# A change to a kernel

A Trainium2 kernel in raw Bass. Each change is traced through the code before it is run; then its result is given, and at the end why.

## The inputs

From the reference program:

~~~python
D_MODEL = 1024
BATCH = 1
SEQ = 1024
DEPTH = 1
CTX_LEN = 256
GRID_W = 64
N_MIXERS = 4
GROUP_WIDTH = D_MODEL // N_MIXERS
HEAD_DIM = 64
N_HEADS = GROUP_WIDTH // HEAD_DIM
CHUNK = 64
CONV_K = 3
GLA_GATE_RANK = 16
GLA_GATE_NORM = 16.0
RWKV_DECAY_RANK = 32
RWKV_A_RANK = 32
RWKV_G_RANK = 64
RWKV_GN_EPS = 64e-5
SSM_STATE = 128
SSM_GROUPS = 2
SSM_HPG = N_HEADS // SSM_GROUPS
SSM_XBC = GROUP_WIDTH + 2 * SSM_GROUPS * SSM_STATE
N_EXPERTS = 64
TOP_K = 8
EXPERT_DIM = 256
SHARED_DIM = 256
ROUTED_SCALE = 2.5
MOE_BLOCK = 128
RMS_EPS = 1e-6
IN_SPLITS = (
    GROUP_WIDTH, GROUP_WIDTH, GROUP_WIDTH, GROUP_WIDTH, GLA_GATE_RANK, GLA_GATE_RANK,
    GROUP_WIDTH, GROUP_WIDTH, GROUP_WIDTH, RWKV_DECAY_RANK, RWKV_DECAY_RANK, RWKV_A_RANK, RWKV_G_RANK,
    GROUP_WIDTH, SSM_XBC, N_HEADS, N_HEADS,
    3 * GROUP_WIDTH, GROUP_WIDTH, N_HEADS, N_HEADS, N_HEADS, N_HEADS,
)
IN_WIDTH = sum(IN_SPLITS)
kernel_name = "hymba_style_bidir_hybrid_moe_block"
~~~

The reference program's inputs, by name, type and shape:

~~~text
x: float32 [1, 1024, 1024]
c: float32 [1, 1024]
ctx: float32 [1, 256, 1024]
c_ctx: float32 [1024]
norm1_g: float32 [1, 1024]
norm2_g: float32 [1, 1024]
w_mod: float32 [1, 1024, 6144]
b_mod: float32 [1, 6144]
w_in: float32 [1, 1024, 4056]
w_out: float32 [1, 1024, 1024]
gla_gate_w2: float32 [1, 2, 16, 256]
gla_gate_b: float32 [1, 2, 256]
gla_norm_g: float32 [1, 256]
rwkv_w_w2: float32 [1, 2, 32, 256]
rwkv_w0: float32 [1, 2, 256]
rwkv_a_w2: float32 [1, 32, 256]
rwkv_a0: float32 [1, 256]
rwkv_g_w2: float32 [1, 64, 256]
rwkv_k_k: float32 [1, 256]
rwkv_k_a: float32 [1, 256]
rwkv_r_k: float32 [1, 4, 64]
rwkv_ln_g: float32 [1, 256]
rwkv_ln_b: float32 [1, 256]
ssm_conv_w: float32 [1, 3, 3, 768]
ssm_conv_b: float32 [1, 768]
ssm_A_log: float32 [1, 2, 4]
ssm_dt_bias: float32 [1, 2, 4]
ssm_D: float32 [1, 4]
ssm_norm_g: float32 [1, 256]
dn_conv_w: float32 [1, 3, 3, 768]
dn_A_log: float32 [1, 2, 4]
dn_dt_bias: float32 [1, 2, 4]
dn_norm_g: float32 [1, 256]
router_w: float32 [1, 1024, 64]
router_bias: float32 [1, 64]
exp_w_gate: float32 [1, 64, 1024, 256]
exp_w_up: float32 [1, 64, 1024, 256]
exp_w_down: float32 [1, 64, 256, 1024]
sh_w_gate: float32 [1, 1024, 256]
sh_w_up: float32 [1, 1024, 256]
sh_w_down: float32 [1, 256, 1024]
final_norm_g: float32 [1024]
~~~

## The kernel

This version passes the check below. Parts that the changes do not touch are left out, as marked.

~~~python
import concourse.bass as bass
from concourse import mybir
from contextlib import ExitStack
F32 = mybir.dt.float32
I32 = mybir.dt.int32
U32 = mybir.dt.uint32
ALU = mybir.AluOpType
ACT = mybir.ActivationFunctionType
AX = mybir.AxisListType
P = 128
D = 1024
KC = D // P
SEQ, CTX = 1024, 256
XT, CT = SEQ // P, CTX // P
# ... lines 15 to 17 left out
NH, HD = 4, 64
# ... lines 19 to 22 left out
NE, TOPK, ED = 64, 8, 256
SUB = 4
BR = P // SUB
NSUB = (SEQ * TOPK + NE * (BR - 1)) // BR
NBLK = -(-NSUB // (2 * SUB)) * 2
# ... lines 28 to 33 stand in the diff
C_Z, C_XBC, C_DT = 1984, 2240, 3008
D_QKV, D_Z, D_BA = 3016, 3784, 4040
class Carve:
    def __init__(self, arena, at):
        self.arena, self.at = arena, at
    def take(self, *shape):
        n = 1
        for s in shape:
            n *= s
        view = self.arena[:, self.at:self.at + n]
        self.at += n
        assert self.at <= self.arena.shape[1], ("SBUF is full", self.at)
        if len(shape) == 2:
            view = view.rearrange("p (a b) -> p a b", a=shape[0])
        elif len(shape) == 3:
            view = view.rearrange("p (a b c) -> p a b c", a=shape[0], b=shape[1])
        elif len(shape) == 4:
            view = view.rearrange("p (a b c d) -> p a b c d", a=shape[0], b=shape[1], c=shape[2])
        return view
def hold(eng, sem, value):
    eng.wait_ge(sem, value)
    if not isinstance(value, int):
        eng.nop(nofuse=True)
class Chain:
    def __init__(self, eng, sem):
        self.eng, self.sem, self.n, self.shift = eng, sem, 0, 0
# ... lines 60 to 107 left out
    for buf, op, base, cm, step, fill in (
            (k.ge, ALU.is_ge, 0, -1, 1, 0.0), (k.gt, ALU.is_gt, 0, -1, 1, 0.0),
            (k.le, ALU.is_ge, 0, 1, -1, 0.0), (k.lt, ALU.is_gt, 0, 1, -1, 0.0)):
# ... lines 111 to 123 left out
    TT = nc.gpsimd.tensor_tensor
# ... lines 125 to 141 left out
def front(nc, k, ctx, cr, x, ctx_in, c, c_ctx, w_mod, b_mod, norm1_g):
    sem = lambda n: ctx.semaphore(n)
# ... lines 144 to 147 left out
    sq, xn_ready, turned, out = (sem("squares_summed"), sem("xn_ready"), sem("x_turned"),
                                 [sem("h_written_by_act"), sem("h_written_by_dve")])
    rows_done, rows_out, cols_done, cols_out, vch = (
        sem("mod_rows_done"), sem("mod_rows_out"), sem("mod_columns_turned"), sem("mod_columns_out"), sem("front_chain"))
    W = cr.take(2, KC, D)
    X = cr.take(NT, D)
    R = cr.take(512)
    sc = cr.take(KC, 32)
    cc = cr.take(2, KC)
    bcol, gcol, modc = cr.take(6, KC), cr.take(KC), cr.take(2, KC, 2)
    ss, rs, ri, rt = (cr.take(NT) for _ in range(4))
    junk = k.hT[:, 0, 0:D]
    ps = k.ps
    wv = w_mod[0].rearrange("(p c) (s n) -> s p c n", c=KC, s=6)
    tiles = [ctx_in[0, t * P:(t + 1) * P, :] for t in range(CT)] + [x[0, t * P:(t + 1) * P, :] for t in range(XT)]
# ... lines 163 to 264 left out
        self.sc, self.cc, self.R = cr.take(KC, 32), cr.take(KC), cr.take(512)
# ... lines 266 to 298 left out
def gla(nc, k, ctx, cr, w_in, gate_w2, gate_b, norm_g, y_dram, c, w_mod, b_mod, norm2_g):
    sem = lambda n: ctx.semaphore("gla_" + n)
# ... lines 301 to 310 left out
    S, SM, tmp, tmp2 = cr.take(2, 2, 2 * HD), cr.take(2, 2, HD), cr.take(2, 2, HD), cr.take(2, 2, HD)
    glT, W2 = cr.take(TOK), cr.take(2 * GW)
    CH, DS = cr.take(4 * NT), cr.take(2 * GW)
    WG, low_end = cr.take(KC, 32), cr.at
# ... lines 315 to 317 left out
    gain = post.take(GW)
    SQ, GS, Y = (post.take(XT, GW) for _ in range(3))
    ss, rs, rt = (post.take(XT * NH) for _ in range(3))
# ... lines 321 to 325 left out
    late = LateModulation(nc, k, sem, slots, Carve(cr.arena, scans + 4 * D), (3, 4), c, w_mod)
    assert post.at <= low_end, (post.at, low_end)
    gain_in, silu, ready, written, pch = (sem("gain_loaded"), sem("silu"), sem("ready"), sem("written"),
# ... lines 329 to 345 left out
    score, update, masked, state, result, result_out, vch = (sem("scores"), sem("updates"), sem("masked"), sem("state"),
                                                             sem("result"), sem("result_out"), sem("dve_chain"))
# ... lines 348 to 359 left out
        at = GW if (g == 0 and t < CT) else 0
# ... lines 361 to 394 left out
            def gates(t):
                if t == 0:
                    pe.wait_ge(w2_in, 16 * (2 * LOW + 1))
                    pe.wait_ge(low_out, 3)
                    pe.wait_ge(ones_set, 1)
                if t >= 4:
                    pe.wait_ge(ls, t - 3)
                nc.tensor.matmul(k.ps[4 + t % 4][:, :], glT[0:ROW + 1, t * P:(t + 1) * P], W2[0:ROW + 1, :],
                                 start=True, stop=True).then_inc(z_ready, 1)
# ... lines 404 to 677 left out
def mamba(nc, k, ctx, cr, w_in, conv_w, conv_b, a_log, dt_bias, d_skip, norm_g, y_dram, c, w_mod, b_mod):
    sem = lambda n: ctx.semaphore("ssm_" + n)
    C = cr.take(6, TOK)
    T = cr.take(NT, 4 * P)
    Z = cr.take(XT, GW)
    DT, A = (cr.take(NT, 2 * NH) for _ in range(2))
# ... lines 684 to 704 left out
    late = [(CTX, 512), (CTX + 512, 512)]
# ... lines 706 to 845 left out
    cr = Carve(cr.arena, top)
# ... lines 847 to 850 left out
    S, tmp, tmp2 = cr.take(2, GW), cr.take(2, GW), cr.take(2, GW)
    cr = Carve(cr.arena, top + GW + NH + 3 * XT * GW + 3 * 2 * XT)
    slots = [cr.take(2, D) for _ in range(5)]
    late = LateModulation(nc, k, sem, slots, cr, (2, 5), c, w_mod)
# ... lines 855 to 857 left out
    sums_done, sums_out, caps, xe_ready, exps, mixed, outs, closed, s_zero, x_act, vch = (
        sem("sums_done"), sem("sums_out"), sem("caps"), sem("xe_ready"), sem("exps"), sem("mixed"), sem("outs_done"),
        sem("closed"), sem("state_zeroed"), sem("x_scaled"), sem("dve_chain"))
# ... lines 861 to 1005 left out
    cr = Carve(cr.arena, top)
    par_in, silu, ready, written, vch2 = (sem("post_loaded"), sem("post_silu"), sem("post_ready"), sem("post_written"),
                                          sem("post_chain"))
    gain, dsk = cr.take(GW), cr.take(NH)
    Y, SQ, GS = (cr.take(XT, GW) for _ in range(3))
    ss, rs, rt = (cr.take(XT * 2) for _ in range(3))
# ... lines 1012 to 1091 left out
        self.M, self.N, self.X, self.T = (cr.take(8, HD) for _ in range(4))
# ... lines 1093 to 1203 left out
        last = nc.vector.tensor_scalar(C[:, ct, lo:], U[:, ct, lo:], WC[:, 4 * n_ct + ct:4 * n_ct + ct + 1], None, ALU.mult)
# ... lines 1205 to 1221 left out
NCH = 2 * NT
def deltanet(nc, k, ctx, cr, w_in, conv_w, a_log, dt_bias, norm_g, yT_dram):
    sem = lambda n: ctx.semaphore("dn_" + n)
    hv = heads
    H = Halves(nc, k, cr)
    C, ZT = cr.take(6, TOK), cr.take(2, TOK)
    TKV = cr.take(NCH, 4, HD)
    BETA, G, TOT, LK, LQ = cr.take(NCH, 2, 2), cr.take(NCH, 2, 2), cr.take(NCH, 2, 2), cr.take(NCH, 2), cr.take(NCH, 2)
# ... lines 1230 to 1237 left out
    RAW, V, SG, SU, SW, SL = (cr.take(NCH, 4, 2) for _ in range(6))
# ... lines 1239 to 1247 left out
    taps_turned, taps_out, acc, silu, ach, vch = (sem("taps_turned"), sem("taps_out"), sem("conv_sum_done"),
                                                  sem("conv_silu_done"), sem("rates_act_chain"), sem("rates_chain"))
    sq, small, grams = sem("squares"), sem("gates_turned"), sem("norms_summed")
# ... lines 1251 to 1256 left out
    late = [(CTX, 512), (CTX + 512, 512)]
# ... lines 1258 to 1260 left out
    with nc.Block() as block:
# ... lines 1262 to 1361 left out
        def turned_to(n):
            kind, m = n // 5, n % 5
# ... lines 1364 to 1482 left out
    cr = Carve(cr.arena, keep)
# ... lines 1484 to 1490 left out
    S, t1, t2, RHS, UU, TQ = (cr.take(4, HD) for _ in range(6))
    b_row, b_gram, b_ks, b_u, b_out = k.ps[3], k.ps[4], k.ps[5], k.ps[6], k.ps[7]
    PAIRS = NT
# ... lines 1494 to 1504 left out
    FIRST = CT
    with nc.Block() as block:
        @block.tensor
        def _(pe):
            def rows(p):
# ... lines 1510 to 1588 left out
            def result(p, u):
# ... lines 1590 to 1619 left out
        def _(pool):
            TT = nc.gpsimd.tensor_tensor
            def terms(dst, cols, masks, p, done):
                for d in range(2):
                    for u in range(2):
                        c = chunk(2 * p + u, d)
# ... lines 1626 to 1646 stand in the diff
                for d in range(2):
                    for u in range(2):
                        c = chunk(2 * p + u, d)
                        x = d * 4 + u * 2
# ... lines 1651 to 1657 stand in the diff
            def gram_k(p):
                act.wait_ge(arg2, p + 1)
                nc.scalar.activation(E, E, ACT.Exp).then_inc(exp2, 1)
            def gram_q(p):
                if p >= FIRST:
                    act.wait_ge(arg3, p - FIRST + 1)
                    nc.scalar.activation(E, E, ACT.Exp).then_inc(exp3, 1)
# ... lines 1665 to 1672 left out
        def _(dve):
# ... lines 1674 to 1677 left out
            def gram_k(p):
                if p - 1 >= FIRST:
                    dve.wait_ge(aq_rdy, p - FIRST)
                dve.wait_ge(rows2, p + 1)
                dve.wait_ge(mc2, p + 1)
                TT(E, x8(b_row[:, :]), MC, ALU.add).then_inc(arg2, 1)
# ... lines 1684 to 1689 left out
            def gram_q(p):
                if p < FIRST:
                    return
                dve.wait_ge(rows3, p - FIRST + 1)
                dve.wait_ge(mc3, p - FIRST + 1)
                dve.wait_ge(n_rdy, p + 1)
                TT(E, x8(b_row[:, :]), MC3, ALU.add).then_inc(arg3, 1)
# ... lines 1697 to 1720 left out
            def result(p, u):
# ... lines 1722 to 1731 left out
                else:
                    dve.sem_inc(o_done, 1)
# ... lines 1734 to 1746 left out
    cr = Carve(cr.arena, top)
    turned_out(nc, k, ctx, cr, "dn", O, GZ, norm_g, yT_dram)
def weave(pairs, order, inverse, stages):
    for p in range(-2, pairs + 1):
        for what, shift in order:
            if not 0 <= p + shift < pairs:
                continue
            if what in stages:
                stages[what](p + shift)
            elif what in POWERS and inverse is not None:
# ... lines 1757 to 1763 stand in the diff
              ("fourth", 0), ("gram zb", 1), ("y4", 0), ("result 0", -1), ("gram zk", 1), ("eighth", 0), ("gram rb", 1),
              ("y8", 0), ("gram rk", 1), ("t32", 0), ("right 1", -1), ("y32", 0), ("solve 1", -1), ("turn k", 1),
              ("t64", 0), ("result 1", -1), ("turn b", 1), ("turn", 1), ("exps", 2), ("y64", 0))
def turned_out(nc, k, ctx, cr, name, O, GZ, norm_g, yT_dram):
    sem = lambda n: ctx.semaphore(name + "_post_" + n)
    gain_in, ready, tr, yr, written, vch = (sem("gain_loaded"), sem("normed"), sem("turned"), sem("y_ready"),
                                            sem("written"), sem("chain"))
    gain = cr.take(2)
    SQ, ON = cr.take(2 * XT, 2, HD), cr.take(2 * XT, 2, HD)
    ss, rs, rt = (cr.take(2 * XT * 2) for _ in range(3))
    YT = cr.take(2, SEQ)
    fl = lambda b: b.rearrange("p c q j -> p (c q) j")
    with nc.Block() as block:
        @block.sync
        def _(sp):
            for q in range(2):
                sp.dma_start(gain[:, q:q + 1], norm_g[0:1, q * P:(q + 1) * P].rearrange("a p -> p a")).then_inc(
# ... lines 1781 to 1799 left out
        def _(dve):
# ... lines 1801 to 1807 left out
            dve.wait_ge(gain_in, 32)
# ... lines 1809 to 1814 left out
def rwkv(nc, k, ctx, cr, low, w_in, w_w2, w0, a_w2, a0, g_w2, k_k, k_a, r_k, ln_g, ln_b, yT_dram, w_out, WO):
    sem = lambda n: ctx.semaphore("rwkv_" + n)
# ... lines 1817 to 1827 left out
    H = Halves(nc, k, cr)
# ... lines 1829 to 1840 left out
    wl_in, kv_in, vr_in, w_zero, w2_in, a2_in, v_in, b_in = (
        sem("low_w_loaded"), [sem(f"kv_w_{c}_loaded") for c in range(KC // 2)], sem("vr_w_loaded"),
        sem("w2_zeroed"), sem("w2_loaded"), sem("a2_loaded"), sem("vectors_loaded"), sem("biases_loaded"))
    low_done, a_out, tanh, gate_in = sem("low_rank_done"), sem("a_low_out"), sem("w_low_out"), sem("g_low_out")
    done, out, mm, sig, sq, ss, ln, vch, eps_set = (
        sem("product_done"), sem("product_out"), sem("logits_ready"), sem("sigmoids_out"), sem("squares"),
# ... lines 1847 to 1850 left out
    late = [(CTX, 512), (CTX + 512, 512)]
# ... lines 1852 to 2046 left out
    cr = Carve(cr.arena, top)
# ... lines 2048 to 2051 left out
    S, t1 = (lo.take(4, HD) for _ in range(2))
# ... lines 2053 to 2056 left out
    PAIRS, FIRST = NT, CT
# ... lines 2058 to 2075 left out
    with nc.Block() as block:
# ... lines 2077 to 2198 left out
            def gram_k(p):
                if p >= 2:
                    inv.pe_done(pool, p - 2, "t64")
                pool.wait_ge(n_rdy, p + 1)
                TT = nc.gpsimd.tensor_tensor
                TT(inv.N0[:, p % 2], NF, each(H.b16, 8), ALU.mult)
                TT(inv.N32[:, p % 2], NF, each(H.l32, 8), ALU.mult)
                TT(inv.N64[:, p % 2], NF, each(H.l64, 8), ALU.mult).then_inc(n_off, 1)
# ... lines 2207 to 2239 left out
        def _(dve):
# ... lines 2241 to 2274 left out
            def result(p, u):
# ... lines 2276 to 2302 left out
    cr = Carve(cr.arena, free_later)
# ... lines 2304 to 2306 left out
    cr = Carve(cr.arena, top - 3 * 2 * TOK)
    GT, G2 = cr.take(2, SEQ), cr.take(GW)
    wo_in = sem("post_w_out_loaded")
    g2_in, normed, rk_rdy, gate, bonus, tr2, scaled, yr, written, pch = (
# ... lines 2311 to 2393 left out
def mixed_out(nc, k, ctx, cr, x, W, y_dram, yT_dram, xn_dram, X1, HT):
    sem = lambda n: ctx.semaphore("mix_" + n)
    y_in, x_in = [sem("y_even"), sem("y_odd")], [sem("x_even"), sem("x_odd")]
    yt, mm, xt = sem("y_turned"), sem("product_done"), sem("xn_turned")
    ya, yd, x1, sq, xn, ha, hd, st, vch = (sem("yT_by_act"), sem("yT_by_dve"), sem("x1_ready"), sem("squares"),
                                           sem("xn_ready"), sem("h_by_act"), sem("h_by_dve"), [sem("xn_even_stored"), sem("xn_odd_stored")],
                                           sem("chain"))
# ... lines 2401 to 2405 left out
    X, XN, junk = (cr.take(2, D) for _ in range(3))
    ss, rs, ri = (cr.take(2, 1) for _ in range(3))
# ... lines 2408 to 2414 left out
    ps = k.ps
    result = lambda t, half: ps[(2 if t % 2 == 0 else 6) + half][:, :]
    with nc.Block() as block:
        @block.sync
        def _(sp):
            def rows(t):
# ... lines 2421 to 2494 left out
        def _(act):
# ... lines 2496 to 2505 left out
            for t in range(XT + 1):
                if t + 1 < XT:
                    turned(t + 1)
                if t >= 1:
# ... lines 2510 to 2513 left out
                    nc.scalar.activation(junk[:, u % 2], X1[:, u], ACT.Square, accum_out=ss[:, u % 2]).then_inc(sq, 1)
# ... lines 2515 to 2519 left out
        def _(dve):
# ... lines 2521 to 2531 left out
            for t in range(XT + 1):
                if t + 1 < XT:
                    turned(t + 1)
                if t >= 1:
                    u = t - 1
                    dve.wait_ge(mm, u + 1)
                    for half in range(2):
                        c = slice(half * 512, (half + 1) * 512)
                        last = nc.vector.tensor_tensor(X1[:, u, c], result(u, half), k.gate[0][:, c], ALU.mult)
                    chain(last)
                    dve.wait_ge(x_in[u % 2], 16 * (u // 2 + 1))
                    nc.vector.tensor_tensor(X1[:, u], X1[:, u], X[:, u % 2], ALU.add).then_inc(x1, 1)
                    dve.wait_ge(sq, u + 1)
# ... lines 2545 to 2550 stand in the diff
                    if u == 0:
                        dve.wait_ge(mul_in, 1)
                        dve.wait_ge(add_in, 1)
                    chain(nc.vector.scalar_tensor_tensor(XN[:, u % 2], X1[:, u], ri[:, u % 2], MULS, ALU.mult, ALU.mult))
                    nc.vector.tensor_tensor(XN[:, u % 2], XN[:, u % 2], ADDS, ALU.add).then_inc(xn, 1)
                    dve.wait_ge(xt, u + 1)
# ... lines 2557 to 2569 stand in the diff
    id2, places, rows_hot, blocks_hot, ids_hot, placed = (
# ... lines 2571 to 2581 stand in the diff
    den = cr.take(XT)
    blk, nb_le, bx = cr.take(NTAB), cr.take(NTAB, NE), cr.take(3, NTAB)
    nb_4, step_4 = cr.take(NTAB, NE), cr.take(NE)
    TK, CI, BI = cr.take(XT).bitcast(I32), cr.take(P).bitcast(I32), cr.take(NTAB).bitcast(I32)
    TOK_F, COUNT, ID2 = cr.take(XT), cr.take(P), cr.take(NE)
# ... lines 2587 to 2592 left out
    ps = k.ps
    with nc.Block() as block:
        @block.gpsimd
        def _(pool):
            nc.gpsimd.iota(TK, [[P, XT]], base=0, channel_multiplier=1).then_inc(tok, 1)
            nc.gpsimd.iota(BI, [[P, NTAB]], base=0, channel_multiplier=1).then_inc(tok, 1)
            nc.gpsimd.iota(CI, [[1, P]], base=0, channel_multiplier=0).then_inc(tok, 1)
# ... lines 2600 to 2602 left out
        @block.sync
        def _(sp):
            sp.dma_start(RW, kc(router_w[0])).then_inc(r_in, 16)
# ... lines 2606 to 2616 stand in the diff
                f, a = n // 2, (n % 2) * 512
                for c in range(KC):
                    last = nc.tensor.matmul(ps[b + 2 * (n % 2)][:, :], W[:, c, f::2], HT[:, c, a:a + 512],
                                            start=(c == 0), stop=(c == KC - 1))
                return last
            pe.wait_ge(r_in, 16)
# ... lines 2623 to 2632 left out
            last.then_inc(lg, 1)
            pe.wait_ge(gu_in, 32)
# ... lines 2635 to 2638 left out
            gate_up(0, 2, WU).then_inc(up, 1)
            for n in range(1, 4):
                if n >= 2:
                    pe.wait_ge(hid, n - 1)
                gate_up(n, 1, WG)
                gate_up(n, 2, WU).then_inc(up, 1)
# ... lines 2645 to 2649 left out
            for t in range(XT):
                pe.wait_ge(rows_hot, t + 1)
                pe.wait_ge(ids_hot, t + 1)
                for s in range(TOPK):
# ... lines 2654 to 2669 stand in the diff
                for t in range(lo, hi):
                    act.wait_ge(blocks_hot, t + 1)
                    nc.scalar.activation(OH_B[:, t % HOT], OH_B[:, t % HOT], ACT.Copy, scale=TOK_F[:, t:t + 1]).then_inc(
# ... lines 2673 to 2677 left out
            act.wait_ge(lg, 1)
            nc.scalar.activation(SC, ps[0][:, :].rearrange("p (t e) -> p t e", e=NE), ACT.Sigmoid).then_inc(sc, 1)
            for n in range(4):
                act.wait_ge(up, n + 1)
                if n >= 2:
                    act.wait_ge(hid, n - 1)
                nc.scalar.activation(SG[:, n % 2], ps[1 + 2 * (n % 2)][:, :], ACT.Silu).then_inc(sil, 1)
# ... lines 2685 to 2688 left out
        def _(dve):
            chain = Chain(dve, vch)
            TT, TS, STT = nc.vector.tensor_tensor, nc.vector.tensor_scalar, nc.vector.scalar_tensor_tensor
            def gated(n):
                f, a = n // 2, (n % 2) * 512
                dve.wait_ge(sil, n + 1)
                TT(HID[:, f, a:a + 512], SG[:, n % 2], ps[2 + 2 * (n % 2)][:, :], ALU.mult).then_inc(hid, 1)
# ... lines 2696 to 2707 left out
            nc.vector.tensor_copy(ID2[NE:P, :], k.ident[NE:P, NE:P]).then_inc(id2, 1)
            dve.wait_ge(sc, 1)
            dve.wait_ge(b_in, 16)
# ... lines 2711 to 2775 left out
            nc.vector.tensor_reduce(bx[:, 0], nb_le[:, :, 0:NE - 1], AX.X, ALU.add).then_inc(bex_t, 1)
# ... lines 2777 to 2786 left out
            nc.vector.tensor_copy(TAB[0:1, NTAB * P:2 * NTAB * P], ps[6][0:1, 0:NTAB * P])
            chain(nc.vector.tensor_copy(TAB[0:1, 2 * NTAB * P:], ps[5][0:1, 0:NTAB * P]))
            dve.wait_ge(placed, XT)
            quarters = IDX[:, 0:NBLK * SUB].rearrange("p (b q) -> p b q", q=SUB)
            for q in range(SUB):
                for r in range(SUB):
# ... lines 2793 to 2806 stand in the diff
        self.half = t + off // 2 if off // 2 else t
        self.q = off % 2
# ... lines 2809 to 2815 stand in the diff
    down_in = [sem(f"down_in_slot{r}") for r in range(DRING)]
    arrived, down_arrived = sem("gates_arrived"), sem("downs_arrived")
    idx, g_in, st = sem("index_ready"), two("rows_gathered"), two("y_stored")
    turned, half_up, up, sil = (sem("rows_turned"), sem("half_up_done"), sem("up_done_plus_one"), sem("silu_done"))
    hid, ht, hto, dn, ya, yd = (sem("hidden_ready"), sem("hidden_turned"), sem("hiddenT_ready"), sem("down_done_plus_one"),
                                sem("y_by_act"), sem("y_by_dve"))
    lo_d, hi_d, lo_a, hi_a = (sem("low_chunks_by_dve"), sem("high_chunks_by_dve"), sem("low_chunks_by_act"),
# ... lines 2823 to 2828 stand in the diff
    HT, SG, H = masks.take(2, 2, P), masks.take(2, ED), masks.take(2, ED)
# ... lines 2830 to 2835 stand in the diff
        at = (u + 1) % SUB * BR
        return slice(at, at + BR)
    def columns(b, u, c):
        at = ((u + 1) % SUB * KC + c) * BR
# ... lines 2840 to 2856 left out
    with nc.Block() as block:
        @block.sync
        def _(sp):
            def gate_up(e, r):
                for n, w in enumerate((wg, wu)):
                    sp.dma_start(WGU[:, r, n], w[0, e].rearrange("e (p c) n -> p (e c) n", c=KC)).then_inc(
                        loaded[r], 16)
            def down(e, r):
                sp.dma_start(WD[:, r], wd[0, e].rearrange("e (p c) n -> p (e c) n", c=2)).then_inc(down_in[r], 16)
            def released(e):
                copied = sp.value_load(END[0:1, bass.ds(e, 1)], min_val=1, max_val=NBLK)
                read = sp.value_load(END[0:1, bass.ds(e + NE, 1)], min_val=1, max_val=NBLK + 1)
# ... lines 2869 to 2921 stand in the diff
                hold(pool, idx, b.n + 1)
                for q in range(SUB):
                    nc.gpsimd.indirect_dma_start(
                        out=G[:, b.q, q], out_offset=None, in_=row_quarters,
                        in_offset=bass.IndirectOffsetOnAxis(ap=ID[:, b.q, q:q + 1], axis=0)).then_inc(g_in[b.q], 16)
# ... lines 2927 to 2932 left out
        def _(pe):
            def hidden(b):
                slot = slot_of(pe, b, SUB - 1)
# ... lines 2936 to 2954 left out
                last.then_inc(up, 1)
# ... lines 2956 to 2960 left out
            def widen(b):
                slot = down_slot_of(pe, b, SUB - 1)
# ... lines 2963 to 2977 left out
                last.then_inc(dn, 1)
            pe.sem_inc(up, 1)
            pe.sem_inc(dn, 1)
            pe.sem_inc(ya, 1)
            pe.sem_inc(yd, 1)
# ... lines 2983 to 2995 left out
        def _(act):
            def copy_downs(b, n=1):
# ... lines 2998 to 3002 left out
                nc.scalar.copy(down_copy(2), down_of(slots[1])).then_inc(dcopy_a, 1)
            def silu(b):
                hold(act, up, b.n + 2)
                nc.scalar.activation(SG[:, b.q], ps[2 + b.q][:, 0:ED], ACT.Silu).then_inc(sil, 1)
            def store(b):
# ... lines 3008 to 3012 left out
                act.dma_start(y_dram[bass.ds(b.n * P, P), :], YB[:, b.q]).then_inc(st[b.q], 16)
# ... lines 3014 to 3016 left out
            def low(b, n=1):
                slot = slot_of(act, b, 2)
# ... lines 3019 to 3021 left out
                nc.scalar.copy(copy_of(2, LOW), part_of(slot, LOW)).then_inc(lo_a, 1)
                return slot
            def high(b, slot, n=1):
                if n:
                    hold(act, up, b.n + 1)
                nc.scalar.copy(copy_of(2, HIGH), part_of(slot, HIGH)).then_inc(hi_a, 1)
            def step(b0, b1, b2):
                if b2 is not None:
                    slot = low(b2)
# ... lines 3031 to 3037 left out
            slot = low(Turn.at(1))
# ... lines 3039 to 3048 left out
            act.wait_ge(st[0], 16 * (TRIPS + 2))
            act.wait_ge(st[1], 16 * (TRIPS + 2))
        @block.vector
        def _(dve):
            def turn(b, n=1):
# ... lines 3054 to 3056 left out
                nc.vector.transpose(XTT[:, b.q], G[:, b.q].rearrange("p q n -> p (q n)")).then_inc(turned, 1)
            def copy_down(b, n=1):
                slot = down_slot_of(dve, b, 0)
# ... lines 3060 to 3062 left out
                nc.vector.tensor_copy(down_copy(0), down_of(slot)).then_inc(dcopy_d, 1)
            def index(b):
                nc.vector.tensor_copy(ID[:, b.q], IDX[:, bass.ds(b.n * SUB, SUB)]).then_inc(idx, 1)
            def gated(b):
                hold(dve, sil, b.n + 1)
                nc.vector.tensor_tensor(H[:, b.q], SG[:, b.q], ps[2 + b.q][:, ED:], ALU.mult).then_inc(hid, 1)
# ... lines 3069 to 3080 left out
            def high(b, slots, n=1):
# ... lines 3082 to 3084 left out
                nc.vector.tensor_copy(copy_of(1, HIGH), part_of(slots[1], HIGH)).then_inc(hi_d, 1)
# ... lines 3086 to 3109 left out
            copy_down(Turn.at(0), 0)
            with dve.Fori(0, TRIPS - 1) as t:
                for off in range(2):
                    step(*(Turn(t, off + d) for d in (0, 1, 2, 3, 5)))
# ... lines 3114 to 3132 stand in the diff
    with nc.Block() as block:
        @block.gpsimd
        def _(pool):
            for n in range(XT * TOPK):
# ... lines 3137 to 3141 left out
                nc.gpsimd.indirect_dma_start(
                    out=G[:, n % NB], out_offset=None, in_=y_dram,
                    in_offset=bass.IndirectOffsetOnAxis(ap=DST[:, t, s:s + 1], axis=0)).then_inc(g_in[n % NB], 16)
        @block.sync
# ... lines 3146 to 3153 stand in the diff
                sp.wait_ge(s, 16 * (XT // 2))
# ... lines 3155 to 3170 stand in the diff
            def diagonals(t):
                if t >= 2:
                    act.wait_ge(summed, t - 1)
                for i in range(BY_PE):
                    last = nc.scalar.activation(DG[:, t % 2, i], k.ident, ACT.Identity,
                                                scale=WK[:, t, BY_DVE + i:BY_DVE + i + 1])
                last.then_inc(diag, 1)
            diagonals(0)
            diagonals(1)
            for t in range(XT):
# ... lines 3181 to 3187 stand in the diff
            def mixed(t):
                A = ACC[:, t % 2]
                for s in range(BY_DVE):
                    n, w = t * TOPK + s, WK[:, t, s:s + 1]
                    dve.wait_ge(g_in[n % NB], 16 * (n // NB + 1))
# ... lines 3193 to 3199 left out
                dve.wait_ge(summed, t + 1)
                for h in range(2):
                    c = slice(h * 512, (h + 1) * 512)
                    last = nc.vector.tensor_tensor(A[:, c], A[:, c], ps[2 * (t % 2) + h][:, :], ALU.add)
# ... lines 3204 to 3218 stand in the diff
                mixed(t)
                if t >= 1:
                    normed(t - 1)
            normed(XT - 1)
def block_kernel(nc, io, out):
    ctx = ExitStack()
    with ctx:
        k = Kernel()
        arena = ctx.enter_context(nc.sbuf_tensor("arena", [P, 52800], F32))
        k.ps = [ctx.enter_context(nc.psum_tensor(f"bank{n}", [P, 512], F32)) for n in range(8)]
        k.ps = [b[:, :] for b in k.ps]
        y_dram = nc.dram_tensor("mixed", (SEQ, 2 * GW), F32, kind="Internal").ap()
        yT_dram = nc.dram_tensor("mixed_turned", (2 * GW, SEQ), F32, kind="Internal").ap()
        cr = Carve(arena, 0)
# ... lines 3233 to 3237 left out
        k.gate = [cr.take(D) for _ in range(2)]
# ... lines 3239 to 3243 left out
        at = lambda a: Carve(arena, a)
# ... lines 3245 to 3257 left out
        with Phase(nc) as c:
            rwkv(nc, k, c, at(free), keep, io["w_in"], io["rwkv_w_w2"], io["rwkv_w0"], io["rwkv_a_w2"], io["rwkv_a0"],
                 io["rwkv_g_w2"], io["rwkv_k_k"], io["rwkv_k_a"], io["rwkv_r_k"], io["rwkv_ln_g"], io["rwkv_ln_b"],
                 yT_dram[0:GW], io["w_out"], WO)
        small = Carve(arena, keep)
        DST, WK = small.take(XT, TOPK).bitcast(I32), small.take(XT, TOPK)
        TAB, IDX = small.take(3 * NTAB * P).bitcast(I32), small.take((NBLK + 2) * SUB).bitcast(I32)
        LAST = small.take(2 * NE).bitcast(I32)
# ... lines 3266 to 3282 stand in the diff
        'ssm_dt_bias', 'ssm_D', 'ssm_norm_g', 'dn_conv_w', 'dn_A_log', 'dn_dt_bias', 'dn_norm_g', 'router_w',
        'router_bias', 'exp_w_gate', 'exp_w_up', 'exp_w_down', 'sh_w_gate', 'sh_w_up', 'sh_w_down', 'final_norm_g']
def kernel(**inputs):
# ... lines 3286 to 3299 left out
~~~

## The check

Each version is built for the chip and then run in the instruction-level simulator with its race detector on. The run must end, and the outputs must be finite and agree with the reference within bounds. A version can fail by a data race, a semaphore race, a deadlock, NaN or inf, wrong values, a read of memory that it has not written, or a refusal by the build. The simulator fills memory that was never written with NaN and refuses most reads of bytes that still belong to an earlier tile.

## Change 1, to the kernel above

~~~diff
--- before.py
+++ after.py
@@ -28,6 +28,7 @@
 NTAB = -(-NBLK * SUB // P)
 RING = 3
 DRING = 5
+DOWN_LAG = 2
 BIG = 1e30
 A_Q, A_G, A_GL = 0, 768, 1024
 B_R, B_WL, B_GL = 1056, 1824, 1920
@@ -1626,21 +1627,23 @@
                         x = d * 4 + u * 2
                         last = TT(dst[:, x:x + 2], over(cols[:, c, d], HD), each(masks[:, d], 2), ALU.add)
                 last.then_inc(done, 1)
-            def gram_k(p):
+            def key_terms(p):
                 if p >= 1:
                     pool.wait_ge(arg2, p)
                 terms(MC, A1, H.strict, p, mc2)
+            def split(p):
                 if p >= 2:
                     inv.pe_done(pool, p - 2, "t64")
                 pool.wait_ge(n_rdy, p + 1)
                 TT(inv.N0[:, p % 2], NF, each(H.b16, 8), ALU.mult)
                 TT(inv.N32[:, p % 2], NF, each(H.l32, 8), ALU.mult)
                 TT(inv.N64[:, p % 2], NF, each(H.l64, 8), ALU.mult).then_inc(n_off, 1)
-            def gram_q(p):
+            def query_terms(p):
                 if p >= FIRST:
                     if p >= FIRST + 1:
                         pool.wait_ge(arg3, p - FIRST)
                     terms(MC3, B, H.causal, p, mc3)
+            def values(p):
                 if p >= 3:
                     pool.wait_ge(outs, 2 * (p - 2))
                     pool.wait_ge(rhs, 2 * (p - 2))
@@ -1651,7 +1654,7 @@
                         TT(KD[:, p % 3, x:x + 2], TKV[:, c, 0:2], over(CK[:, c, d], HD), ALU.mult)
                         last = TT(BV[:, p % 3, x:x + 2], TKV[:, c, 2:4], over(BETA[:, c, d], HD), ALU.mult)
                 last.then_inc(kv_rdy, 1)
-            weave(PAIRS, DELTA_ORDER, None, {"grams": gram_k, "query grams": gram_q})
+            weave(PAIRS, DELTA_ORDER, None, {"key terms": key_terms, "split": split, "query terms": query_terms, "values": values})
         @block.scalar
         def _(act):
             nc.scalar.activation(GZ, ZT[:, :, CTX:], ACT.Silu)
@@ -1757,7 +1760,8 @@
                 inverse(what, p + shift)
 POWERS = ("turn", "square", "y2", "fourth", "y4", "eighth", "y8", "t32", "y32", "t64", "y64")
 DELTA_ORDER = (("square", 0), ("against 0", -1), ("y2", 0), ("solve 0", -1), ("decay 0", -1), ("fourth", 0),
-               ("rows", 1), ("result 0", -1), ("y4", 0), ("grams", 1), ("eighth", 0), ("query rows", 1), ("y8", 0),
+               ("rows", 1), ("result 0", -1), ("y4", 0), ("grams", 1), ("split", 1), ("values", 1),
+               ("key terms", 2), ("query terms", 2), ("eighth", 0), ("query rows", 1), ("y8", 0),
                ("against 1", -1), ("t32", 0), ("solve 1", -1), ("decay 1", -1), ("y32", 0), ("result 1", -1), ("turn", 1),
                ("t64", 0), ("query grams", 1), ("y64", 0))
 WIDE_ORDER = (("square", 0), ("prepare keys", 1), ("right 0", -1), ("y2", 0), ("prepare queries", 1), ("solve 0", -1),
@@ -2545,6 +2549,7 @@
                     chain(nc.vector.tensor_scalar(rs[:, u % 2], ss[:, u % 2], 1.0 / D, RMS_EPS, ALU.mult, ALU.add))
                     rsqrt(nc, chain, rs[:, u % 2], ri[:, u % 2], rt)
                     if u >= 2:
+                        dve.wait_ge(st[u % 2], 16 * (u // 2))
                         dve.wait_ge(xt, u - 1)
                     if u >= 2:
                         dve.wait_ge(xp, u - 1)
@@ -2557,13 +2562,13 @@
                     for c in range(KC // 2, KC):
                         last = nc.vector.tensor_copy(HT[:, c, u * P:(u + 1) * P], ps[5][:, (c - 4) * P:(c - 3) * P])
                     last.then_inc(hd, 1)
-def shared_and_route(nc, k, ctx, cr, HT, router_w, router_b, wg, wu, wd, X1, base_dram, DST, WK, TAB, LAST,
+def shared_and_route(nc, k, ctx, cr, HT, router_w, router_b, wg, wu, X1, base_dram, hid_dram, DST, WK, TAB, LAST,
                      IDX):
     sem = lambda n: ctx.semaphore("route_" + n)
-    r_in, b_in, gu_in, d_in = sem("router_loaded"), sem("bias_loaded"), sem("gate_up_loaded"), sem("down_loaded")
-    lg, sc, up, sil, hid, dn, vch = (sem("logits_ready"), sem("scores_ready"), sem("up_done"), sem("silu_done"),
-                                     sem("hidden_ready"), sem("down_done"), sem("chain"))
-    out, base, st = sem("product_gated"), sem("base_ready"), sem("base_stored")
+    r_in, b_in, gu_in = sem("router_loaded"), sem("bias_loaded"), sem("gate_up_loaded")
+    lg, sc, up, sil, hid, vch = (sem("logits_ready"), sem("scores_ready"), sem("up_done"), sem("silu_done"),
+                                 sem("hidden_ready"), sem("chain"))
+    st = sem("base_stored")
     m_ready, cum, tok, ids, bex_t, bex_r, half_lg, turned_in = (
         sem("mask_ready"), sem("ranks_ready"), sem("counts_made"), sem("ids_made"), sem("block_ends_counted"),
         sem("block_experts_turned"), sem("logits_by_expert"), sem("logits_out"))
@@ -2571,11 +2576,11 @@
         sem("stacked_identity"), sem("places_ready"), sem("rows_hot"), sem("blocks_hot"), sem("ids_hot"),
         sem("tile_placed"))
     SC, SB = cr.take(XT, NE), cr.take(XT, NE)
-    T = cr.take(2, 512)
     RW, RB = cr.take(KC, NE), cr.take(NE)
-    WG, WU, WD = cr.take(KC, ED), cr.take(KC, ED), cr.take(2, D)
+    WG, WU = cr.take(KC, ED), cr.take(KC, ED)
     HID = cr.take(2, SEQ)
     SG = cr.take(2, 512)
+    hid_st = sem("hidden_stored")
     M, W, RK, DS, R, SEL, RNK, TOT = (cr.take(XT, NE) for _ in range(8))
     T8, DF = cr.take(XT, 8), cr.take(XT, 8)
     OFF, NB, END, ST, ONE, step, up_to = (cr.take(NE) for _ in range(7))
@@ -2606,11 +2611,13 @@
             sp.dma_start(RB, router_b[0:1, :].to_broadcast([P, NE])).then_inc(b_in, 16)
             sp.dma_start(WG, kc(wg[0])).then_inc(gu_in, 16)
             sp.dma_start(WU, kc(wu[0])).then_inc(gu_in, 16)
-            sp.dma_start(WD, wd[0].rearrange("(p c) n -> p c n", c=2)).then_inc(d_in, 16)
             for t in range(XT):
-                sp.wait_ge(base, 2 * t + 2)
                 sp.dma_start(base_dram[t * P:(t + 1) * P, :], X1[:, t]).then_inc(st, 16)
+            for f in range(2):
+                sp.wait_ge(hid, 2 * f + 2)
+                sp.dma_start(hid_dram[:, f * SEQ:(f + 1) * SEQ], HID[:, f]).then_inc(hid_st, 16)
             sp.wait_ge(st, 16 * XT)
+            sp.wait_ge(hid_st, 32)
         @block.tensor
         def _(pe):
             def gate_up(n, b, W):
@@ -2654,16 +2661,6 @@
                     last = nc.tensor.matmul(ps[0][:, 0:NBLK], OH_R[:, t % HOT, s], OH_B[:, t % HOT, s],
                                             start=(t == 0 and s == 0), stop=(t == XT - 1 and s == TOPK - 1))
                 last.then_inc(placed, 1)
-            pe.wait_ge(d_in, 16)
-            pe.wait_ge(hid, 4)
-            for n in range(2 * XT):
-                t, half = n // 2, n % 2
-                if n >= 4:
-                    pe.wait_ge(out, n - 3)
-                for f in range(2):
-                    last = nc.tensor.matmul(ps[1 + n % 4][:, :], HID[:, f, t * P:(t + 1) * P],
-                                            WD[:, f, half * 512:(half + 1) * 512], start=(f == 0), stop=(f == 1))
-                last.then_inc(dn, 1)
         @block.scalar
         def _(act):
             def hot_ids(lo, hi):
@@ -2793,14 +2790,6 @@
                     last = TS(quarters[r * BR:(r + 1) * BR, :, q], ps[0][q * BR:(q + 1) * BR, 0:NBLK], float(SUB),
                               float(r), ALU.mult, ALU.add)
             chain(last)
-            for n in range(2 * XT):
-                c = slice((n % 2) * 512, (n % 2 + 1) * 512)
-                dve.wait_ge(dn, n + 1)
-                if n >= 2:
-                    dve.wait_ge(base, n - 1)
-                TT(T[:, n % 2], ps[1 + n % 4][:, :], k.gate[1][:, c], ALU.mult).then_inc(out, 1)
-                dve.wait_ge(out, n + 1)
-                TT(X1[:, n // 2, c], X1[:, n // 2, c], T[:, n % 2], ALU.add).then_inc(base, 1)
 class Turn:
     def __init__(self, t, off):
         self.n = t * 2 + off if off else t * 2
@@ -2809,7 +2798,7 @@
     @classmethod
     def at(cls, n):
         return cls(0, n)
-def experts(nc, k, ctx, cr, wg, wu, wd, xn_dram, y_dram, TAB, END, IDX):
+def experts(nc, k, ctx, cr, wg, wu, wd, xn_dram, y_dram, TAB, END, IDX, base_dram, hid_dram, sh_down):
     sem = lambda n: ctx.semaphore("exp_" + n)
     two = lambda n: [sem(n + "_even"), sem(n + "_odd")]
     loaded = [sem(f"gate_up_in_slot{r}") for r in range(RING)]
@@ -2823,6 +2812,7 @@
                               sem("high_chunks_by_act"))
     dcopy_d, dcopy_a = sem("down_copied_by_dve"), sem("downs_copied_by_act")
     WGU, WD = cr.take(RING, 2, KC, ED), cr.take(DRING, 2, D)
+    others = cr.at
     masks = Carve(cr.arena, P)
     G, XTT, YB = cr.take(2, SUB, D // SUB), cr.take(2, D), masks.take(2, D)
     WC, WDC = cr.take(SUB - 1, 2, KC, ED), cr.take(SUB - 1, 2, D)
@@ -2830,6 +2820,12 @@
     ID = cr.take(2, SUB).bitcast(I32)
     row_quarters = xn_dram.rearrange("t (r n) -> (t r) n", r=SUB)
     ps = k.ps
+    gates_of = lambda e: WGU[:, e % RING].rearrange("p g c n -> p (g c n)")
+    downs_of = lambda e: WD[:, e % DRING].rearrange("p f n -> p (f n)")
+    late_in = sem("combining_loaded")
+    tiles = [downs_of(e)[:, h * D:(h + 1) * D] for e in (NE - 5, NE - 4, NE - 3) for h in range(2)]
+    tiles += [gates_of(NE - 2)[:, h * D:(h + 1) * D] for h in range(2)]
+    HS, WS = gates_of(NE - 3)[:, 0:2 * SEQ], gates_of(NE - 3)[:, 2 * SEQ:2 * SEQ + 2 * D]
     TRIPS = NBLK // 2 - 1
     LOW, HIGH = slice(0, KC // 2), slice(KC // 2, KC)
     def rows(u):
@@ -2869,53 +2865,75 @@
                 return copied, read
             def at(i, n):
                 return i * ROUND + n if n else i * ROUND
-            def follow(j, i):
-                e, gates, downs = FROM + j, i * DRING, i * RING
+            def gates(i, e):
                 copied, read = released(at(i, e - RING))
                 hold(sp, hi_d, copied)
                 hold(sp, hi_a, copied)
                 hold(sp, up, read)
                 gate_up(bass.ds(at(i, e), 1), e % RING)
-                hold(sp, down_in[(e - 1) % DRING], downs * 16 + (16 * ((e - 1) // DRING) + 16))
+            def gates_landed(i, e):
+                hold(sp, loaded[e % RING], i * (DRING * 32) + 32 * (e // RING + 1))
+                sp.sem_inc(arrived, 1)
+            def downs(i, f):
+                if f >= DRING:
+                    copied, read = released(at(i, f - DRING))
+                    hold(sp, dcopy_d, copied)
+                    hold(sp, dcopy_a, copied)
+                    hold(sp, dn, read)
+                down(bass.ds(at(i, f), 1), f % DRING)
+            def down_landed(i, f):
+                hold(sp, down_in[f % DRING], i * (RING * 16) + 16 * (f // DRING + 1))
                 sp.sem_inc(down_arrived, 1)
-                copied, read = released(at(i, e - DRING))
+            def follow(i, e):
+                gates(i, e)
+                downs(i, e - DOWN_LAG)
+                gates_landed(i, e)
+                down_landed(i, e - DOWN_LAG - 1)
+            ROUND, FROM = RING * DRING, DRING + DOWN_LAG
+            sp.sem_inc(st[0], 16)
+            sp.sem_inc(st[1], 16)
+            gate_up(bass.ds(0, 1), 0)
+            down(bass.ds(0, 1), 0)
+            gate_up(bass.ds(1, 1), 1)
+            sp.wait_ge(g_in[0], 16 * SUB)
+            gate_up(bass.ds(2, 1), 2)
+            gates_landed(0, 0)
+            gates_landed(0, 1)
+            downs(0, 1)
+            gates_landed(0, 2)
+            down_landed(0, 0)
+            for e in range(RING, FROM):
+                follow(0, e)
+            with sp.Fori(0, (NE - FROM) // ROUND) as i:
+                for j in range(ROUND):
+                    follow(i, FROM + j)
+            for e in range(FROM + (NE - FROM) // ROUND * ROUND, NE):
+                follow(0, e)
+            for f in range(NE - DOWN_LAG, NE):
+                downs(0, f)
+            for f in range(NE - DOWN_LAG - 1, NE):
+                down_landed(0, f)
+            for n, e in enumerate((NE - 5, NE - 4, NE - 3)):
+                copied, read = released(e)
+                if n == 2:
+                    hold(sp, hi_d, copied)
+                    hold(sp, hi_a, copied)
+                    hold(sp, up, read)
+                    sp.dma_start(HS, hid_dram).then_inc(late_in, 16)
+                    sp.dma_start(WS.rearrange("p (c n) -> p c n", c=2),
+                                 sh_down[0].rearrange("(p c) n -> p c n", c=2)).then_inc(late_in, 16)
                 hold(sp, dcopy_d, copied)
                 hold(sp, dcopy_a, copied)
                 hold(sp, dn, read)
-                down(bass.ds(at(i, e), 1), e % DRING)
-                hold(sp, loaded[e % RING], gates * 32 + (32 * (e // RING) + 32))
-                sp.sem_inc(arrived, 1)
-            ROUND, FROM = RING * DRING, DRING
-            sp.sem_inc(st[0], 16)
-            sp.sem_inc(st[1], 16)
-            for e in range(RING):
-                gate_up(bass.ds(e, 1), e)
-                down(bass.ds(e, 1), e)
-            for e in range(RING, DRING):
-                down(bass.ds(e, 1), e)
-            for e in range(RING):
-                sp.wait_ge(loaded[e], 32)
-                sp.sem_inc(arrived, 1)
-                if e < RING - 1:
-                    sp.wait_ge(down_in[e], 16)
-                    sp.sem_inc(down_arrived, 1)
-            for e in range(RING, DRING):
-                copied, read = released(e - RING)
-                hold(sp, hi_d, copied)
-                hold(sp, hi_a, copied)
-                hold(sp, up, read)
-                gate_up(bass.ds(e, 1), e % RING)
-                sp.wait_ge(down_in[e - 1], 16)
-                sp.sem_inc(down_arrived, 1)
-                sp.wait_ge(loaded[e % RING], 64)
-                sp.sem_inc(arrived, 1)
-            with sp.Fori(0, (NE - FROM) // ROUND) as i:
-                for j in range(ROUND):
-                    follow(j, i)
-            for j in range((NE - FROM) // ROUND * ROUND, NE - FROM):
-                follow(j, 0)
-            sp.wait_ge(down_in[(NE - 1) % DRING], 16 * (1 + (NE - 1) // DRING))
-            sp.sem_inc(down_arrived, 1)
+                for t in (2 * n, 2 * n + 1):
+                    sp.dma_start(tiles[t], base_dram[t * P:(t + 1) * P, :]).then_inc(late_in, 16)
+            copied, read = released(NE - 2)
+            hold(sp, hi_d, copied)
+            hold(sp, hi_a, copied)
+            hold(sp, up, read)
+            for t in (XT - 2, XT - 1):
+                sp.dma_start(tiles[t], base_dram[t * P:(t + 1) * P, :]).then_inc(late_in, 16)
+            sp.wait_ge(late_in, 16 * (XT + 2))
         @block.gpsimd
         def _(pool):
             def gather(b):
@@ -3114,19 +3132,25 @@
             for n in range(NBLK - 4, NBLK - 1):
                 step(*(Turn.at(n + d) if n + d < NBLK else None for d in (0, 1, 2, 3, 5)))
             store(Turn.at(NBLK - 1))
-def combine(nc, k, ctx, cr, base_dram, DST, WK, y_dram, final_g, out):
+    return others, gates_of(NE - 1), tiles, HS, WS
+def combine(nc, k, ctx, late, arena, DST, WK, y_dram, final_g, out):
+    others, slot, X1, HS, WS = late
+    cr = Carve(arena, others)
     sem = lambda n: ctx.semaphore("fin_" + n)
     NB = 2 * TOPK
     BY_DVE = 3
     BY_PE = TOPK - BY_DVE
-    g_in, gain_in, base_in = ([sem(f"rows_{n}") for n in range(NB)], sem("gain"),
-                              [sem(f"base_{t}_loaded") for t in range(XT)])
+    g_in, gain_in = [sem(f"rows_{n}") for n in range(NB)], sem("gain")
     used, diag, summed, added, vch = (sem("rows_used"), sem("diagonals"), sem("rows_summed_by_pe"),
                                       sem("sums_added"), sem("chain"))
     mix, sq, ready, st = sem("mixed"), sem("squares"), sem("ready"), [sem("even_stored"), sem("odd_stored")]
-    X1, ACC, G = cr.take(XT, D), cr.take(2, D), cr.take(NB, D)
+    G = cr.take(NB, D)
     DG = cr.take(2, BY_PE, P)
-    FG, junk, OUT = cr.take(D), cr.take(2, D), cr.take(2, D)
+    FG, junk = cr.take(D), cr.take(2, D)
+    ACC = slot[:, 0:2 * D].rearrange("p (a n) -> p a n", a=2)
+    OUT = slot[:, 2 * D:4 * D].rearrange("p (a n) -> p a n", a=2)
+    hidden = HS.rearrange("p (f n) -> p f n", f=2)
+    down = WS.rearrange("p (f n) -> p f n", f=2)
     ss, rs, ri = (cr.take(2, 1) for _ in range(3))
     rt = cr.take(1)
     ps = k.ps
@@ -3146,8 +3170,6 @@
         def _(sp):
             sp.dma_start(FG, final_g.rearrange("(a n) -> a n", a=1).to_broadcast([P, D])).then_inc(gain_in, 16)
             for t in range(XT):
-                sp.dma_start(X1[:, t], base_dram[t * P:(t + 1) * P, :]).then_inc(base_in[t], 16)
-            for t in range(XT):
                 sp.wait_ge(ready, t + 1)
                 sp.dma_start(out[0, t * P:(t + 1) * P, :], OUT[:, t % 2]).then_inc(st[t % 2], 16)
             for s in st:
@@ -3155,16 +3177,20 @@
         @block.tensor
         def _(pe):
             for t in range(XT):
-                pe.wait_ge(diag, t + 1)
                 if t >= 2:
                     pe.wait_ge(added, t - 1)
+                for h in range(2):
+                    for f in range(2):
+                        nc.tensor.matmul(ps[2 * (t % 2) + h][:, :], hidden[:, f, t * P:(t + 1) * P],
+                                         down[:, f, h * 512:(h + 1) * 512], start=(f == 0), stop=False)
+                pe.wait_ge(diag, t + 1)
                 for i in range(BY_PE):
                     n = t * TOPK + BY_DVE + i
                     pe.wait_ge(g_in[n % NB], 16 * (n // NB + 1))
                     for h in range(2):
                         last = nc.tensor.matmul(ps[2 * (t % 2) + h][:, :], DG[:, t % 2, i],
                                                 G[:, n % NB, h * 512:(h + 1) * 512],
-                                                start=(i == 0), stop=(i == BY_PE - 1))
+                                                start=False, stop=(i == BY_PE - 1))
                 last.then_inc(summed, 1)
         @block.scalar
         def _(act):
@@ -3181,7 +3207,7 @@
                 if t + 2 < XT:
                     diagonals(t + 2)
                 act.wait_ge(mix, t + 1)
-                nc.scalar.activation(junk[:, t % 2], X1[:, t], ACT.Square, accum_out=ss[:, t % 2]).then_inc(sq, 1)
+                nc.scalar.activation(junk[:, t % 2], X1[t], ACT.Square, accum_out=ss[:, t % 2]).then_inc(sq, 1)
         @block.vector
         def _(dve):
             chain = Chain(dve, vch)
@@ -3204,15 +3230,14 @@
                 last.then_inc(added, 1)
                 dve.wait_ge(added, t + 1)
                 chain(nc.vector.tensor_tensor(A, A, k.gate[1], ALU.mult))
-                dve.wait_ge(base_in[t], 16)
-                nc.vector.tensor_tensor(X1[:, t], X1[:, t], A, ALU.add).then_inc(mix, 1)
+                nc.vector.tensor_tensor(X1[t], X1[t], A, ALU.add).then_inc(mix, 1)
             def normed(t):
                 dve.wait_ge(sq, t + 1)
                 chain(nc.vector.tensor_scalar(rs[:, t % 2], ss[:, t % 2], 1.0 / D, RMS_EPS, ALU.mult, ALU.add))
                 rsqrt(nc, chain, rs[:, t % 2], ri[:, t % 2], rt)
                 if t >= 2:
                     dve.wait_ge(st[t % 2], 16 * (t // 2))
-                nc.vector.scalar_tensor_tensor(OUT[:, t % 2], X1[:, t], ri[:, t % 2], FG, ALU.mult,
+                nc.vector.scalar_tensor_tensor(OUT[:, t % 2], X1[t], ri[:, t % 2], FG, ALU.mult,
                                                ALU.mult).then_inc(ready, 1)
             dve.wait_ge(gain_in, 16)
             for t in range(XT):
@@ -3266,17 +3291,19 @@
         rest = small.at
         X1, HT = small.take(XT, D), small.take(KC, SEQ)
         xn_dram = nc.dram_tensor("normed_rows", (SEQ, D), F32, kind="Internal").ap()
+        hid_dram = nc.dram_tensor("shared_hidden", (P, 2 * SEQ), F32, kind="Internal").ap()
         base_dram = nc.dram_tensor("rows_before_experts", (SEQ, D), F32, kind="Internal").ap()
         yb_dram = nc.dram_tensor("expert_rows", (NBLK * P, D), F32, kind="Internal").ap()
         with Phase(nc) as c:
             mixed_out(nc, k, c, at(small.at), io["x"], WO, y_dram, yT_dram, xn_dram, X1, HT)
         with Phase(nc) as c:
             shared_and_route(nc, k, c, at(small.at), HT, io["router_w"], io["router_bias"], io["sh_w_gate"],
-                             io["sh_w_up"], io["sh_w_down"], X1, base_dram, DST, WK, TAB, LAST, IDX)
+                             io["sh_w_up"], X1, base_dram, hid_dram, DST, WK, TAB, LAST, IDX)
         with Phase(nc) as c:
-            experts(nc, k, c, at(rest), io["exp_w_gate"], io["exp_w_up"], io["exp_w_down"], xn_dram, yb_dram, TAB, LAST, IDX)
+            late = experts(nc, k, c, at(rest), io["exp_w_gate"], io["exp_w_up"], io["exp_w_down"], xn_dram, yb_dram, TAB, LAST, IDX,
+                           base_dram, hid_dram, io["sh_w_down"])
         with Phase(nc) as c:
-            combine(nc, k, c, at(rest), base_dram, DST, WK, yb_dram, io["final_norm_g"], out)
+            combine(nc, k, c, late, arena, DST, WK, yb_dram, io["final_norm_g"], out)
 _INS = ['x', 'c', 'ctx', 'c_ctx', 'norm1_g', 'norm2_g', 'w_mod', 'b_mod', 'w_in', 'w_out',
         'gla_gate_w2', 'gla_gate_b', 'gla_norm_g', 'rwkv_w_w2', 'rwkv_w0', 'rwkv_a_w2', 'rwkv_a0', 'rwkv_g_w2',
         'rwkv_k_k', 'rwkv_k_a', 'rwkv_r_k', 'rwkv_ln_g', 'rwkv_ln_b', 'ssm_conv_w', 'ssm_conv_b', 'ssm_A_log',
~~~

### Trace

1. The diff, hunk by hunk.
- A constant `DOWN_LAG = 2`.
- deltanet pool: `gram_k`/`gram_q` become `key_terms`, `split`, `query_terms`, `values` (MC, MC3, N0/N32/N64, KD, BV; semaphores arg2, arg3, mc2, mc3, n_off, kv_rdy).
- `DELTA_ORDER`: four new stages, two at shift 1 and two at shift 2.
- mixed_out: an added wait on `st[u % 2]` before XN is rewritten.
- shared_and_route: the shared down product, T, WD and semaphores base/out/dn/d_in go. X1 is stored directly, and HID goes to `hid_dram`.
- experts: SP prologue, ring loop and tail are rewritten. Late loads go into retired slots of WGU and WD.
- combine: X1 tiles, HS, WS, ACC and OUT live in those slots. PE adds the shared product in the same PSUM group.
- block_kernel: new DRAM tensor and arguments.

2. Does the new pool order in deltanet block? At p=-2 pool does key terms 0. At p=-1 it does split 0, values 0, then key terms 1, which waits `arg2 >= 1`. DVE gives that in `gram_k(0)`, after `mc2 >= 1` from key terms 0. In a middle trip p=4: split 5, values 5, key terms 6 (waits arg2 >= 6, DVE gram_k(5), same trip), query terms 6 (waits arg3 >= 6-FIRST=4, DVE gram_q(5), later in the trip). gram_q(5) needs mc3 >= 4, which query terms 5 gave one trip earlier. No printed wait closes a cycle. `values(5)` waits `outs`/`rhs` >= 6, which belongs to pairs up to 2. Engines whose dictionaries lack the new names fall to `elif what in POWERS`, which the names do not match.

3. MC has one buffer. Is it rewritten while being read? `pool.wait_ge(arg2, p)` follows the DVE add that reads MC for p-1. MC3 has the same form with arg3. Closed.

4. mixed_out: for u=2 the wait is st[0] >= 16, the store of XN 0. For u=7 it is st[1] >= 48, the stores of 1, 3 and 5. The store of u itself needs `xn`, incremented later, so each target counts only earlier stores.

5. shared_and_route: X1 is complete from the preceding phase, and the DVE loop that changed it is gone, so the direct store has no writer beside it. HID half f=0 holds n=0,1 and waits `hid >= 2`; f=1 waits 4. `sp.wait_ge(hid_st, 32)` covers both. The removed waits on dn, out, base and d_in left together with their increments.

6. The experts SP program, by hand. The prologue issues:
`gate_up(0)`, `down(0)`, `gate_up(1)`, a wait on g_in[0] >= 64, `gate_up(2)`, `gates_landed(0, 0)`, `gates_landed(0, 1)`, `downs(0, 1)`, `gates_landed(0, 2)`, `down_landed(0, 0)`.
State: down_in[0] = 16 has been waited for, down_arrived = 1, and expert 1's down weights are in flight to WD slot 1 with `.then_inc(down_in[1], 16)`. No wait on down_in[1] has been made.

7. Next is `for e in range(RING, FROM)`, with FROM = 5+2 = 7. `follow(0, 3)` calls `gates(0, 3)`, then `downs(i, e - DOWN_LAG)` = `downs(0, 1)`. That is expert 1 again. Since 1 < DRING, `if f >= DRING` is false and there is no hold: `down(bass.ds(at(i, f), 1), f % DRING)` starts a second DMA into WD[:, 1] at once. Then `gates_landed(0, 3)`, and `down_landed(0, 3-2-1)` = `down_landed(0, 0)` again: down_in[0] >= 16 is already true, so `sp.sem_inc(down_arrived, 1)` makes it 2 with expert 0 counted twice.

8. Does something between the two DMAs order them? Between them lie gates_landed(0, 2) on loaded[2], down_landed(0, 0) on down_in[0], and gates(0, 3), which holds hi_d, hi_a and up for expert 0. None watches down_in[1]. Could the expert-0 hold imply it through a consumer? A consumer of downs learns of arrival through `down_arrived`, which is 1 here and speaks of expert 0 alone. The Trainium skill's DMA page says two DMAs on the same queue are not ordered and only the full completion increment shows that data has landed. So two writes to WD slot 1 are unordered. Both carry the same bytes, yet it remains two unordered writes to one SBUF range.

9. What follows from it? `follow(0, 4)` does `down_landed(0, 1)`: down_in[1] >= 16 with two 16-increments issued. The same page warns that shared increments of two transfers can fill the count before either has landed. Later, `down_landed(0, 6)` waits for 16*(6//5+1) = 32, which the duplicate pair alone supplies. Further, down_arrived = 2 lets a reader of expert 1 pass with no wait on down_in[1] made. That read is unordered with the second DMA write.

10. Could a deadlock come before step 7? gates(0, 3) needs hi_d, hi_a and up for expert 0, with three gate slots and one down slot arrived. The bodies of `step` are mostly left out, so their need of downs cannot be settled fully. Experts come in ascending order along the sub-blocks, so a block before the last one of expert 0 holds only expert 0, whose downs are counted. Nothing printed shows a cycle.

11. Loop arithmetic elsewhere. (64-7)//15 = 3 trips cover e = 7..51, and the rest covers 52..63. gates_landed adds 5*32 per trip and down_landed 3*16 per trip, each matching 15 experts over 3 and 5 slots. In trip 0, downs(i, 5) takes released(at(i, 0)) = i*ROUND. The tail issues 62 and 63. Only the prologue disagrees with the lag: its last two down operations are repeated by follow(0, 3).

12. Late loads. Gate slots: 61 → 1, 62 → 2, 63 → 0. Down slots: 59 → 4, 60 → 0, 61 → 1, while 62 and 63 use 2 and 3. Each retired slot is held by its releases before the load. HS and WS take 2048 + 2048 = 4096 floats, exactly a slot. `sp.wait_ge(late_in, 16 * (XT + 2))` = 160 counts 8 tiles and 2 loads. These hold, provided the counters are right.

13. combine. PE for t starts with `start=(f == 0)` on each of the banks 2*(t%2)+h, then accumulates with start=False. `added >= t-1` protects the bank pair's earlier readers. HS and WS landed inside the previous phase. G begins at `others`, past WD. ACC and OUT use slot 0 of WGU, 4096 floats. Closed.

14. Weighing. The duplicate issue into WD slot 1 happens on every schedule, in `follow(0, 3)`, with no wait on down_in[1] between the two writes. It precedes the wait on `down_in[1]` in `follow(0, 4)`. The early down_arrived can also make a consumer's read race with the second DMA. The data race is expected first. Wrong values are less likely to be the first sign, since the repeated load carries the same data.

Verdict before the run: it fails with a data race (chance of passing: 4 in 100).

### Result

The version failed with a data race.

~~~text
RaceCondition: Single-core race (core 0)
WRITE(arena) without proper synchronization with prior op WRITE(arena) that updates exp_down_in_slot1 to 16, but this WRITE only waited on exp_down_in_slot1 >= 0 since its last clear or decrement (153 increments before that are not counted). Both are SDMA packets (numbered per (queue, engine) ring, over the whole run, in the order their producers registered them): prior is packets on HWDGE queue of SP (qSPDynamicHW) engines 0,1,2,3,4,5,6,7,8,9,10,11,12,13,14,15 (#202 on engine 0); current is packets on HWDGE queue of SP (qSPDynamicHW) engines 0,1,2,3,4,5,6,7,8,9,10,11,12,13,14,15 (#205 on engi [cut]
Prior Instruction I-16472 :  SP DMACopy out=[dt.float32@arena_set+21256:[[52800, 128], [1, 2048]]] in=[dt.float32@in_exp_w_down_dram_set+262144:[[2048, 128], [1, 2048]]] queue=qSPDynamicHW mode=Copy oob_is_err=True cce_op=AluOpType.bypass single_packet=False ant_dge_precooked=True  update:S[exp_down_in_slot1]+=16
Current Instruction I-16503 :  SP DMACopy out=[dt.float32@arena_set+21256:[[52800, 128], [1, 2048]]] in=[dt.float32@in_exp_w_down_dram_set+262144:[[2048, 128], [1, 2048]]] queue=qSPDynamicHW mode=Copy oob_is_err=True cce_op=AluOpType.bypass single_packet=False ant_dge_precooked=True  update:S[exp_down_in_slot1]+=16
~~~

## Trying a fix

Steps 7 and 8 found it: I-16472 is the prologue's `downs(0, 1)`, I-16503 the repeat in `follow(0, 3)`, zero waited on `exp_down_in_slot1`; the message is cut after that. The prologue fits a lag of 1. Deleting its calls instead would put expert 0's arrival behind `gates(0, 3)`.

~~~diff
--- before.py
+++ after.py
@@ -29,5 +29,5 @@
 RING = 3
 DRING = 5
-DOWN_LAG = 2
+DOWN_LAG = 1
 BIG = 1e30
 A_Q, A_G, A_GL = 0, 768, 1024
~~~

Now `follow(0, 3)` issues down 2 and counts down 1, so each expert occurs once. `FROM` is 6, three trips cover 6 to 50, and the tail issues 63 and counts 62 and 63. Before `gates(i, e)` the downs through e-3 are counted, which multi-block experts likely need. The remaining risk is a deadlock through left-out `step` bodies, or a fault in the late loads or `combine`, which the race hid. Chance of passing: 85 in 100.

The patched version passed the check.

The patched version passed, which bears out the counts 6 to 50, 63, and 62 with 63; it was not run on a chip. The patch cures the fault: each down load is issued and counted once. It gives up one expert of the lag, since `follow` now issues e-1. That blocks of one expert need its downs before `gates(i, e)` was a guess at left-out lines of `step`; no run tested it alone.

## Why change 1 failed

The deciding rule is in the message and in the Trainium skill's DMA page: the same queue does not make an earlier write land before a later one, and only the full completion increment shows that a transfer has landed.

Before the change each down load was issued once. A load that reused a slot came after a wait on that slot's `down_in` and after the holds on `dcopy_d`, `dcopy_a` and `dn`.

On a chip. A chip could be harmed (not run). The two copies carry equal bytes, but the surplus 1 in `down_arrived` can let expert 2's reader pass before expert 2's weights land, and expert 1's reader may pass early.

The trace in hindsight. The forecast was right. Step 7 decided it, by unrolling `follow(0, 3)` against the prologue of step 6; step 8 ruled out any ordering through expert 0's releases. Recounted for the failing version: 16*(6//5+1) = 32, (64-7)//15 = 3 trips over e = 7..51, and 16 * (XT + 2) = 160.

Step 10 rested on left-out lines of `step`. The first result shows that the checker met the race first, and does not settle freedom from deadlock by itself; the patched version ran to its end, with a smaller lag. The second fault, the doubled count on `down_in[1]` and `down_arrived` (step 9), is absent from the patched version. Its pass also supports steps 2 to 5, 12 and 13, in the simulator, as those parts are unchanged there.

To carry over. When a ring's prologue is rewritten beside a steady-state loop with a lag, unroll the first loop call and check that each item is issued once and counted once. Early items skip the release holds here, so a repeated load of one is unordered unless the engine that issues it first learns of the full completion of the earlier load, for instance by waiting for it.
